# A change to a kernel

A Trainium2 kernel in raw Bass. Each change is traced through the code before it is run; then its result is given, and at the end why.

## The inputs

From the reference program:

~~~python
D_MODEL = 2048
BATCH = 1
SEQ = 256
DEPTH = 1
PLE_DIM = 256
MIX_WIDTH = D_MODEL
HG_KEY = 128
HG_VAL = 128
HG_WIDTH = MIX_WIDTH // 2
HG_HEADS = HG_WIDTH // HG_KEY
ATT_HEAD_DIM = 128
ATT_WIDTH = MIX_WIDTH - HG_WIDTH
ATT_HEADS = ATT_WIDTH // ATT_HEAD_DIM
DILATED_BRANCHES = ((128, 1), (512, 4), (2048, 16))
ATT_BLOCK = 128
CHUNK = 64
D_FF = 5632
CONV_WIDTH = 3
EPS = 1e-6
IN_SIZES = (HG_WIDTH, HG_WIDTH, HG_WIDTH, HG_WIDTH, ATT_WIDTH, ATT_WIDTH, ATT_WIDTH)
IN_COLS = sum(IN_SIZES)
Q_BLOCK = 128
MIX_WIDTH_2 = D_MODEL
DIFF_HEADS = 4
DIFF_QK_DIM = 128
DIFF_V_DIM = 2 * DIFF_QK_DIM
DIFF_WIDTH = DIFF_HEADS * DIFF_V_DIM
GMLP_CHUNK = 128
GMLP_GROUPS = 8
GMLP_GROUP_DIM = 128
GMLP_WIDTH = GMLP_GROUPS * GMLP_GROUP_DIM
IN_DIM = 3 * DIFF_HEADS * 2 * DIFF_QK_DIM // 2 * 2 // 2 * 1 + 0
IN_DIM = 2 * (DIFF_HEADS * 2 * DIFF_QK_DIM) + DIFF_WIDTH + 2 * GMLP_WIDTH
NUM_BUCKETS = 32
MAX_DISTANCE = 128
FFN_HIDDEN = ((8 * D_MODEL // 3 + 255) // 256) * 256
def setup_inputs(seed=0):
    out = dict(first_inputs(seed))
    for name, value in second_inputs(seed + 1).items():
        if name != "x":
            out[name + "_2"] = value
    return out
def setup_inputs(seed=0):
    import zlib
    import numpy as np
    out = dict(_drawn_inputs(seed))
    spreads = {}
    factors = {'conv_b': 2.922,
     'ffn_norm_g_2': 2.906,
     'lambda_q1_2': 5.532,
     'lambda_k2_2': 64.0,
     'subln_g_2': 3.622,
     'gmlp_ln_g_2': 5.632,
     'gmlp_ln_b_2': 23.254,
     'gmlp_b_2': 4.703}
    for name, (base, spread) in spreads.items():
        noise = np.random.default_rng([zlib.crc32(name.encode()), seed]).standard_normal(out[name].shape)
        drawn = base * np.exp(spread * noise) if base else spread * noise
        out[name] = __import__('jax').numpy.asarray(drawn.astype(out[name].dtype))
    for name, factor in factors.items():
        out[name] = (out[name] * factor).astype(out[name].dtype)
    return out
~~~

## The kernel

This version passes the check below. Parts that the changes do not touch are left out, as marked.

~~~python
import itertools
from contextlib import ExitStack
import concourse.bass as bass
import numpy as np
from concourse import mybir
ALU = mybir.AluOpType
ACT = mybir.ActivationFunctionType
AX = mybir.AxisListType
F32 = mybir.dt.float32
F32R = mybir.dt.float32r
U32 = mybir.dt.uint32
P = 128
S = 256
D = 2048
KT = D // P
# ... lines 16 to 18 left out
HH = 8
# ... lines 20 to 22 left out
OUT_ORDER = (2, 3, 0, 1)
# ... lines 24 to 48 left out
RAW = 4
# ... lines 50 to 64 left out
def stream_plan():
    plan, chunk, group, used = {}, 0, 0, [0] * RAW
    last = [None] * RAW
    for name, iters, body, per in PHASES:
# ... lines 69 to 76 left out
        plan[name] = dict(iters=iters, body=body, per=per, chunk=chunk, group=group,
                          used=list(used), uses=uses, back=back)
        chunk += iters * body
        group += 2 * IN1_ROWS if name == "in1" else 6 if name == "in2" else iters * 2 if name in COLUMN_PHASES else 0
        used = [u + iters * n for u, n in zip(used, uses)]
    return plan
def two_blocks_program(nc: bass.Bass, t: dict, out: bass.AP):
    plan = stream_plan()
    ctx = ExitStack()
    with ctx:
# ... lines 87 to 89 left out
        def sem(name):
            if name not in sems:
                sems[name] = ctx.enter_context(nc.semaphore(name))
            return sems[name]
# ... lines 94 to 104 left out
        ident = sb("ident", [P, P])
# ... lines 106 to 109 left out
        with nc.sbuf_tensor("ff", [P, 16, S], F32) as ff:
            pass
        ff_place = sb("ff_place", [P, 12, S])
        p_x = sb("p_x", [P, 2, 2 * S], F32R)
        ff_sum = [ff[:, 4 * i:4 * i + 4, :] for i in range(2)]
        ff_out = [ff[:, 4 * i + 8:4 * i + 12, :] for i in range(2)]
        eps = sb("eps", [P, 1])
        stat = sb("stat", [P, 64])
        lam = sb("lam", [P, 8])
        tok = sb("tok", [P, 90])
        lb = sb("lb", [P, 4 * HH])
# ... lines 121 to 126 stand in the diff
        col = {}
        at = 0
        for rows in ROW_TILES:
# ... lines 130 to 136 left out
        def xw(a, n):
            return xa_work[:, a:a + n]
        def ffw(a, n):
            return ff[:, :, :].rearrange("p k t -> p (k t)")[:, a:a + n]
        def tiles(ap):
            return ap.rearrange("p (k t) -> p k t", t=S)
# ... lines 143 to 159 left out
        hg_k = ffw(0, 2048)
# ... lines 161 to 166 left out
        y_rows = {"out1": gw(14336, 4096).rearrange("p (a c) -> p a c", a=2),
                  "down1": xw(4096, 4096).rearrange("p (a c) -> p a c", a=2)}
        final_rows = gw(14336, 4096).rearrange("p (a c) -> p a c", a=2)
        gain_row = {"out1": gw(12288, 2048), "down1": ffw(0, 2048), "out": gw(12288, 2048)}
        square_out = {"out1": gw(4096, 1024), "down1": ffw(2048, 1024), "up": gw(5120, 1024), "in2": gw(8192, 1024),
                      "glu": gw(10240, 1024), "out": gw(10240, 1024)}
        glu_gate, glu_rows = [ap.rearrange("p (a c) -> p a c", a=2) for ap in (ffw(2048, 1024), ffw(0, 1024))]
        block_turned, staged = ffw(3072, 1024), ffw(1024, 1024)
        query_rows, query_turned = ffw(2048, 1024).rearrange("p (a c) -> p a c", a=2), ffw(3072, 1024)
        h_turned = {"in2": xw(4096, 1024), "glu": gw(14336, 1024), "pg2": xw(6144, 1024)}
        h_staged = {"in2": xw(5120, 1024), "glu": gw(15360, 1024), "pg2": xw(7168, 1024)}
# ... lines 178 to 180 left out
        sigmoids = {"pg1": [ffw(0, 1024), ffw(1024, 1024)], "pg2": [gw(8192, 1024), gw(9216, 1024)]}
        pe_out = {"pe1": gw(8192, 4096), "pe2": gw(10240, 4096)}
        pe_back = {"pe1": xw(0, 4096), "pe2": ffw(0, 4096)}
# ... lines 184 to 190 left out
        def block_columns(turned, a):
            return turned.rearrange("p (j a k r) -> p a k j r", j=4, a=2, r=32)[:, a]
        def staged_half(blocks, a):
            return blocks.rearrange("p (i a k r) -> p a k i r", i=4, a=2, r=32)[:, a]
# ... lines 195 to 200 left out
        def in_blocks(ap):
            return ap.rearrange("p k (i r) -> p k i r", r=32)
        def turn_bank(q):
            return 4 + 2 * (q % 2)
        bias = gw(10240, 1024).rearrange("p (h k) -> p h k", h=4)
# ... lines 206 to 212 stand in the diff
        ln_rows = [ffw(2048, 1024), ffw(3072, 1024)]
        in2_tok = gw(4096, 2048).rearrange("p (a h e) -> p a h e", a=2, h=4)
        vn_tok = gw(8192, 2048).rearrange("p (a n c) -> p a n c", a=2, c=P)
        spatial_out = gw(6144, 2048)
        factor_u = [xw(4608 + 1024 * n, 1024) for n in range(2)]
        diff_rows = ffw(0, 2048)
        lam_in = gw(5376, 512)
        p0 = gw(8192, 1024).rearrange("p (n k) -> p n k", n=8)
        p1 = ffw(2048, 2048).rearrange("p (n k) -> p n k", n=8)
        pt_att = gw(9216, 3072)
        av_tok = gw(12288, 2048).rearrange("p (n e) -> p n e", e=P)
        d0 = xw(0, 1024).rearrange("p (n k) -> p n k", n=8)
        d1 = xw(1024, 2048).rearrange("p (n k) -> p n k", n=8)
        def row_source(name):
            src = t["conv_w"][0, int(name[-1])] if name[:-1] == "conv_w" else \
                t[name] if name == "final_norm_g_2" else t[name][0]
            return src.rearrange("(n c) -> n c", c=P)
        g_high = g[:, FT - KT:FT, :]
        FACTORS = {"in1": ("ln_mix_pre", xa), "out1": (None, g), "up": ("ln_ffn_pre", xa), "pg1": (None, g),
# ... lines 232 to 235 left out
        def chunk_no(ph, i, j):
            return plan[ph]["chunk"] + i * plan[ph]["body"] + j
        def iterations(eng, ph, body, peel=0, unroll=False, tail=0):
            n = plan[ph]["iters"]
            if unroll or n - peel - tail < 2:
# ... lines 241 to 249 left out
        def steps(by_iteration):
            return lambda i: by_iteration[i]() if isinstance(i, int) and i in by_iteration else None
        def positions(by_chunk):
            return {j: steps({c // 8: f for c, f in by_chunk.items() if c % 8 == j}) for j in range(8)}
# ... lines 254 to 256 left out
        def _(sp):
            def weight(w, k0, nk, c0, n):
                return w.rearrange("(k p) n -> p k n", p=P)[:, k0:k0 + nk, bass.ds(c0, n)]
            def load(ph, i, j, src, peeled=True):
# ... lines 261 to 268 left out
                sp.dma_start(raw[s][:, :].rearrange("p (k n) -> p k n", k=k), src).then_inc(sem(f"raw_landed{s}"), 16)
            def columns(ph, mats, width, kts=KT, at=None, order=None, peel=0, column=None, after=None):
                def body(i):
                    for j in range(plan[ph]["body"]):
                        if at and j in at:
                            at[j](i)
                        if ph == "in1" and isinstance(i, int) and i == 0 and j < RAW:
                            continue
                        gr, q = divmod(j, kts // 4)
                        w = mats[gr]
                        if order:
                            q = order[q]
                        load(ph, i, j, weight(w[0], 4 * q, 4, (column(i) if column else i * width) + w[1], 512), peel > 0)
                    if after:
                        after(i)
                iterations(sp, ph, body, peel=peel, unroll=order is not None)
# ... lines 285 to 313 left out
            def block_column(dram, j):
                return bass.AP(dram.tensor, dram.offset + 256 * j, [[1024, 32], [32 * 1024, 4], [1, 256]])
            def block_rows(ap, j):
                return ap[32 * j:32 * (j + 1), :].rearrange("p (i m) -> p i m", i=4)
# ... lines 318 to 325 left out
            def take_queries(n):
                def take(i):
                    if i == 3 + n // 2:
# ... lines 329 to 331 left out
                        for j in range(4):
                            sp.dma_start(block_rows(query_blocks[n], j), block_column(up_turned_dram, j)).then_inc(sem("blocks_loaded"), 16)
# ... lines 334 to 336 left out
            columns("in1", [(t["w_in"][0], 0), (t["w_in"][0], 512)], 1024, peel=7,
                    at={1: both(put_queries(0), put_queries(2)), 2: both(take_queries(0), take_queries(2)),
                        5: both(put_queries(1), put_queries(3)), 6: both(take_queries(1), take_queries(3))},
                    column=lambda i: 1024 * IN1_ORDER[i], after=lambda i: store_bias() if i == 0 else None)
            def load_row(name, src):
                sp.dma_start(gain_row[name], src.broadcast_to([P, D])).then_inc(sem("gain_row_landed"), 16)
            def load_down_row(i):
                sp.wait_ge(sem("up_low"), plan["up"]["iters"])
                load_row("down1", t["ln_ffn_post"])
            def load_final_row(i):
# ... lines 347 to 356 stand in the diff
                sp.wait_ge(sem("pe_read"), 4 * no)
                sp.dma_start(embeds_dram[no - 1], pe_out[ph]).then_inc(sem("pe_stored"), 16)
            def take_back(ph):
                no = int(ph[-1])
                sp.wait_ge(sem("pe_stored"), 16 * no)
                sp.dma_start(pe_back[ph], embeds_dram[no - 1]).then_inc(sem("pe_loaded"), 16)
            def take_first(i):
                sp.wait_ge(sem("chunks_multiplied"), plan["down1"]["chunk"])
                take_back("pe1")
            def take_second(i):
                sp.wait_ge(sem("glu_low"), plan["glu"]["iters"])
# ... lines 368 to 371 left out
            def take_blocks(n):
                sp.wait_ge(sem("blocks_stored"), n * 16 + 16 * BEFORE_GLU)
                for j in range(4):
                    sp.dma_start(block_rows(staged, j), block_column(turned_dram, j)).then_inc(sem("blocks_loaded"), 16)
# ... lines 376 to 378 left out
            def take_up_blocks(i, gr):
                sp.wait_ge(sem("blocks_stored"), i * 32 + (16 * gr + 16 + 16 * IN1_TURNS))
                for j in range(4):
                    sp.dma_start(block_rows(up_staged, j), block_column(up_turned_dram, j)).then_inc(sem("blocks_loaded"), 16)
# ... lines 383 to 390 left out
            def take_h(i):
                sp.wait_ge(sem("up_summed1"), plan["up"]["iters"])
# ... lines 393 to 401 left out
            def take_h_blocks(ph, q):
                sp.wait_ge(sem("blocks_stored"), 16 * (h_block_no(ph, q) + 1))
                if q:
                    sp.wait_ge(sem("factor_ready"), FACTOR[ph] + q)
                for j in range(4):
                    sp.dma_start(block_rows(h_staged[ph], j), block_column(up_turned_dram, j)).then_inc(sem("blocks_loaded"), 16)
            def at_step(n, f):
                return lambda i: f() if i == n else None
# ... lines 410 to 416 stand in the diff
                        5: earlier(lambda i: put_up_blocks(i - 1, 1)), 6: put_h},
                    after=lambda i: put_away("pe1") if isinstance(i, int) and i == 0 else None)
            w = t["w_down"][0]
# ... lines 420 to 426 stand in the diff
                    peel=1,
                    at={2: at_step(1, lambda: put_h_blocks("in2", 0)), 3: at_step(1, lambda: take_h_blocks("in2", 0)),
# ... lines 429 to 431 left out
            for hd in range(4):
                skew = bass.AP(bias_dram.tensor, bias_dram.offset + hd * 512, [[1, P], [1, S]])
# ... lines 434 to 440 left out
            columns("in2", [(t["w_in_2"][0], 0), (t["w_in_2"][0], 512)], 1024, peel=5,
                    column=lambda i: 1024 * IN2_ORDER[i])
            columns("out2", [(t["w_out_2"][0], 0), (t["w_out_2"][0], 512)], 1024, peel=2,
                    at={1: at_step(1, lambda: put_h_blocks("glu", 0)), 2: at_step(1, lambda: take_h_blocks("glu", 0)),
                        5: at_step(1, lambda: put_h_blocks("glu", 1)), 6: at_step(1, lambda: take_h_blocks("glu", 1))})
            columns("glu", [(t["ffn_w1_2"][0], 0), (t["ffn_w3_2"][0], 0)], 512, peel=2,
                    at={6: earlier(put_blocks), 7: earlier(take_blocks)})
            w = t["ffn_w2_2"][0]
            columns("down2", [(w, 0), (w, 512)], 1024, kts=FT,
                    at={6: lambda i: put_blocks(plan["glu"]["iters"]), 7: lambda i: take_blocks(plan["glu"]["iters"]),
                        8: take_second,
                        16: lambda i: put_h_blocks("pg2", 0), 17: lambda i: take_h_blocks("pg2", 0)})
            columns("down2b", [(w, 1024), (w, 1536)], 1024, kts=FT,
                    at={5: lambda i: put_h_blocks("pg2", 1), 6: lambda i: take_h_blocks("pg2", 1),
                        16: lambda i: put_h_blocks("pg2", 2), 17: lambda i: take_h_blocks("pg2", 2)})
            columns("pg2", [(t["pl_w_gate_2"][0], 0), (t["pl_w_gate_2"][0], 512)], 1024, at={6: load_final_row}, peel=2)
# ... lines 457 to 461 left out
        def bank(n, k=1):
            return ps[:, n:n + k, :].rearrange("p b c -> p (b c)")
# ... lines 464 to 480 left out
        def _(pool):
# ... lines 482 to 520 left out
            def up_products(i):
# ... lines 522 to 526 left out
                pool.tensor_tensor(g[:, bass.ds(i * 4, 4), S:2 * S], ff_sum[1][:, :, :],
                                   g[:, bass.ds(i * 4, 4), 0:S].bitcast(F32), ALU.subtract).then_inc(sem("up_low"), 1)
# ... lines 529 to 550 left out
        def _(act):
            A = nc.scalar.activation
            def high(ph, i, j):
# ... lines 554 to 561 left out
                A(w_hi[j % SPLIT][:, :], raw[s][:, :], ACT.Copy).then_inc(sem("w_hi_ready"), 1)
            def root_table(cell=63):
# ... lines 564 to 585 left out
            def turned_high(ph, q):
                gain, x = FACTORS[ph]
                act.wait_ge(sem("turned"), TURNED[ph] + q + 1)
                src = bank(turn_bank(q), 2)
# ... lines 590 to 604 left out
            def high_part(x, q, src):
                A(x[:, 4 * q:4 * q + 4, 0:S], src, ACT.Copy).then_inc(sem("factor_high"), 1)
            def first(f):
                return lambda i: f() if isinstance(i, int) and i == 0 else None
            def stream(ph, at=None, peel=0, unroll=False, tail=0, started=False, late=False):
                at = at or {}
                last = ph == NPH[-1]
                final = (plan[ph]["iters"] - 1, plan[ph]["body"] - 1)
                def body(i):
                    for j in range(plan[ph]["body"]):
                        if not (last and i == plan[ph]["iters"] - 1 and j + SPLIT >= plan[ph]["body"]) \
                                and not (late and (i, j) == final) and not (started and isinstance(i, int) and i == 0 and j == 0):
                            high(ph, i, j + SPLIT)
                        if j in at:
                            at[j](i)
                iterations(act, ph, body, peel=peel, unroll=last or unroll, tail=tail)
# ... lines 621 to 628 left out
            A(stat[:, 12:13], eps[:, 0:1], ACT.Copy).then_inc(sem("table_loaded"), 1)
# ... lines 630 to 635 left out
            def x_square(a):
                for landed in ("x_first_landed", "x_landed0", "x_landed1", "x_landed2"):
                    act.wait_ge(sem(landed), 32)
                A(ffw(a * D, D), x_in[:, a * D:(a + 1) * D], ACT.Square, accum_out=tok[:, a:a + 1]).then_inc(sem("x_squared"), 1)
# ... lines 640 to 646 left out
            A(w_hi[0][:, 0:1024], raw[0][:, 0:1024], ACT.Copy).then_inc(sem("first_half_high"), 1)
# ... lines 648 to 650 left out
            A(w_hi[0][:, 1024:2048], raw[0][:, 1024:2048], ACT.Copy).then_inc(sem("w_hi_ready"), 1)
# ... lines 652 to 663 left out
            def gate_sigmoid():
                act.wait_ge(sem("banks_read"), 2)
                A(z[:, 2048:4096], z[:, 2048:4096], ACT.Sigmoid).then_inc(sem("f_sigmoid"), 1)
            def query_silu():
                act.wait_ge(sem("banks_read"), 4)
# ... lines 669 to 693 left out
            def probabilities(rows_, c):
                act.wait_ge(sem("att_inverse"), 1)
                for n in range(8):
                    A(rows_[:, n, :], rows_[:, n, :], ACT.Copy, scale=stat[:, c + n:c + n + 1]).then_inc(sem("att_probs"), 1)
            def turned_probabilities(n, at, b):
                act.wait_ge(sem("att_transposed"), n)
                A(pt_att[:, at:at + 1024], bank(b, 2), ACT.Copy).then_inc(sem("att_probs_copied"), 1)
# ... lines 701 to 713 left out
            def hgrn_high(q):
                act.wait_ge(sem("hg_turned"), q + 1)
                for k in range(4):
                    last = A(g[:, 4 * q + k, 0:S], bank(4 + 2 * q, 2)[:, k * S:(k + 1) * S], ACT.Copy,
                             scale=c_of("hgrn_norm", 4 * q + k, 1))
                last.then_inc(sem("factor_high"), 1)
            stream("in1", unroll=True, at=positions({
# ... lines 721 to 735 left out
                35: lambda: rows(4, 12288, 0, ACT.Copy),
                slot(7) + 1: lambda: decay(7),
                39: lambda: rows(5, 12288, 1, ACT.Copy),
                40: lambda: exponentials(1, p1),
                42: lambda: exponentials(2, p0),
                43: lambda: rows(6, 4096, 0, ACT.Copy),
# ... lines 742 to 744 left out
                47: lambda: rows(7, 4096, 1, ACT.Copy),
# ... lines 746 to 749 left out
                53: head_roots,
                55: lambda: (rows(9, 6144, 1, ACT.Silu), hgrn_high(0))}))
# ... lines 752 to 759 stand in the diff
                    act.wait_ge(sem("embed_half"), 2 * (no - 1) + n // 2 + 1)
                else:
                    act.wait_ge(sem("chunks_multiplied"), chunk_no(ph, 0, n // 2) + 1)
                A(pe_out[ph][:, 1024 * n:1024 * (n + 1)], bank(2 * (n % 2), 2), ACT.Copy).then_inc(sem("pe_read"), 1)
# ... lines 764 to 771 stand in the diff
            high("out1", 1, 9)
            embed_group("pe1", 0)
            embed_group("pe1", 1)
# ... lines 775 to 786 left out
            def up_evacuation(i, gr):
# ... lines 788 to 793 left out
                for a in range(2):
                    last = A(up_rows[:, a, :], bank(2 * gr + a), ACT.Copy, scale=tok[:, NORMS["up"] + 12 + a:NORMS["up"] + 13 + a])
                last.then_inc(sem("up_rows"), 1)
            def up_columns(i, gr):
                act.wait_ge(sem("blocks_loaded"), i * 128 + (64 * gr + 64 + 64 * IN1_TURNS))
                if not (isinstance(i, int) and i == 0):
                    act.wait_ge(*((sem("up_low"), i) if gr else (sem("up_conv0"), i * 8)))
                for a in range(2):
                    last = A(in_blocks(ff_sum[gr][:, :, a * P:(a + 1) * P]), staged_half(up_staged, a), ACT.Copy)
                last.then_inc(sem(f"up_summed{gr}"), 1)
            def affine(ph, gr):
                def f(i):
# ... lines 806 to 808 left out
                    for n in range(4):
                        c = i * 4 + (44 * gr + n)
                        A(ff_out[gr][:, n, :], ff_sum[gr][:, n, :], ACT.Identity,
                          bias=cols[:, bass.ds(c + col["conv_b"], 1)],
                          scale=cols[:, bass.ds(c + col["conv_w2"], 1)]).then_inc(sem(f"{ph}_tap{gr}"), 1)
                return f
            def gelu_gate(i):
                act.wait_ge(sem("up_conv0"), i * 8 + 8)
                A(ff_out[0][:, :, :], ff_out[0][:, :, :], ACT.Gelu_apprx_tanh).then_inc(sem("up_gate_ready"), 1)
# ... lines 818 to 825 left out
            def glu_high(i):
                act.wait_ge(sem("blocks_loaded"), i * 64 + 64 * (BEFORE_GLU + 1))
                for a in range(2):
                    last = A(in_blocks(g[:, bass.ds(i * 4, 4), a * P:(a + 1) * P]), staged_half(staged, a), ACT.Copy)
                last.then_inc(sem("glu_high"), 1)
            def product_high(i):
                act.wait_ge(sem("up_product"), i + 1)
                A(g[:, bass.ds(i * 4, 4), 0:S], ff_sum[1][:, :, :], ACT.Copy).then_inc(sem("up_high"), 1)
# ... lines 834 to 844 left out
            stream("up", {0: lambda i: (first(lambda: token_roots("up"))(i), earlier(affine("up", 0))(i), earlier(product_high_stored, 2)(i)),
# ... lines 846 to 848 left out
            ups = plan["up"]["iters"]
            stream("down1", unroll=True, at={
                0: lambda i: (affine("up", 0)(ups - 1), product_high(ups - 2)),
# ... lines 852 to 858 stand in the diff
                10: lambda i: mixed_square("down1", 2, 0, done("down1b", 0, 10), HALVES["down1b"] + 1),
                20: lambda i: root_table()})
            mixed_square("down1", 3, 1, done("down1b", 0, 21), HALVES["down1b"] + 2)
            token_roots("down1")
# ... lines 863 to 879 left out
            stream("pg1", unroll=True, started=True, late=True, at={
                0: steps({1: lambda: (row_squares("in2", 1), staged_high("in2", 0))}),
                3: lambda i: sigmoid("pg1", 2 * i),
                4: lambda i: (row_squares("in2", 2 * i), steps({1: lambda: staged_high("in2", 1)})(i)),
                5: steps({1: lambda: turned_high("in2", 2)}),
                7: steps({0: lambda: sigmoid("pg1", 1)})})
            sigmoid("pg1", 3)
            high("pg1", 1, 9)
            def masks_turned():
                act.wait_ge(sem("ws_transposed"), 1)
                A(gw(11264, 1024), bank(0, 2), ACT.Copy).then_inc(sem("ws_ready"), 1)
                act.wait_ge(sem("bias_flipped"), 1)
                A(gw(10240, 1024), bank(2, 2), ACT.Copy).then_inc(sem("bias_flipped"), 1)
# ... lines 893 to 898 left out
            def diff_values(gr):
                act.wait_ge(sem("chunks_multiplied"), done("in2", 3, 4 * gr + 3))
                for a in range(2):
                    last = A(gw(4096 + 1024 * a + 512 * gr, 512), bank(2 * gr + a), ACT.Copy,
# ... lines 903 to 916 left out
            def factor_gelu(gr):
                act.wait_ge(sem("banks_read"), plan["in2"]["group"] + 5 + gr)
# ... lines 919 to 922 left out
            def map_copies():
                act.wait_ge(sem("diff_transposed"), 1)
                A(xw(3072, 1536), bank(4, 3), ACT.Copy).then_inc(sem("diff_probs_copied"), 1)
# ... lines 926 to 978 left out
            def last_sigmoid(a):
                A(sigmoids["pg2"][1][:, 512 * a:512 * (a + 1)], bank(2 + a), ACT.Sigmoid).then_inc(sem("last_sigmoid"), 1)
                root_table(60 + a)
# ... lines 982 to 999 left out
            A(o, o, ACT.Copy, scale=tok[:, NORMS["out"] + 13:NORMS["out"] + 14]).then_inc(sem("out_rows"), 1)
# ... lines 1001 to 1003 left out
        def _(pe):
            mm = nc.tensor.matmul
            def turn(ph, q):
# ... lines 1007 to 1012 left out
                for k in range(4):
                    for a in range(2):
                        last = nc.tensor.transpose(bank(turn_bank(q), 2)[:, k * S + a * P:k * S + (a + 1) * P],
                                                   h_rows[:, a, (4 * q + k) * P:(4 * q + k + 1) * P],
                                                   mirror if a and ph == "in1" else ident[:, :])
                last.then_inc(sem("turned"), 1)
            def spread_scale(ph):
                pe.wait_ge(sem("scale_diagonal"), SPREAD[ph])
                for a in range(2):
                    last = mm(bank(7)[:, a * P:(a + 1) * P], ones[:, :], part[:, a * P:(a + 1) * P], start=True, stop=True)
# ... lines 1023 to 1036 stand in the diff
                return mm(ps[:, 4 * gr + n, 0:S], lo[:, k, w], x[:, 0:S], start=False, stop=end)
            def by_narrow_columns(gr, n, k, x, hi, lo, begin, end):
                w = slice(n * P, (n + 1) * P)
# ... lines 1040 to 1055 left out
            def group_free(ph, i, gr):
                first_groups = plan[ph]["group"]
                if ph == "in1":
# ... lines 1059 to 1063 left out
                    elif n:
                        pe.wait_ge(sem("banks_read"), n - 1)
                elif ph == "out1":
# ... lines 1067 to 1074 left out
                elif ph == "down1":
                    pe.wait_ge(sem("up_rows"), plan["up"]["iters"] * 2 + (gr - 1))
# ... lines 1077 to 1093 left out
                elif ph == "out2":
                    pe.wait_ge(sem("banks_read"), first_groups + gr - 1)
                elif ph == "in2" and i == 2:
                    pe.wait_ge(sem("banks_read"), first_groups + 3)
# ... lines 1098 to 1101 left out
                else:
                    pe.wait_ge(sem("banks_read"), first_groups + i * 2 + (gr - 1))
# ... lines 1104 to 1116 left out
            def stream(ph, x, ready=None, order=None, at=None, middle=None, tail=0, peel=0, unroll=False, inside=None):
# ... lines 1118 to 1182 left out
            def embedding(ph, after, turned):
                no = int(ph[-1])
                pe.wait_ge(sem("p_ready"), no)
# ... lines 1186 to 1283 left out
            def turn_probabilities(n):
# ... lines 1285 to 1293 left out
                for k in range(8):
                    src = p0[:, k, :] if n == 2 else p1[:, k, n * P:(n + 1) * P]
# ... lines 1296 to 1307 left out
            def recurrent_rows():
                pe.wait_ge(sem("factor_ready"), FACTOR["out1"] + 2)
# ... lines 1310 to 1317 left out
            def turn_recurrent(q):
                pe.wait_ge(sem("hg_gated"), q + 1)
                for k in range(4):
                    for a in range(2):
                        last = nc.tensor.transpose(bank(4 + 2 * q, 2)[:, k * S + a * P:k * S + (a + 1) * P],
                                                   hg_rows[:, 1024 * a + (4 * q + k) * P:1024 * a + (4 * q + k + 1) * P],
                                                   mirror if a else ident[:, :])
                last.then_inc(sem("hg_turned"), 1)
            stream("in1", xa, ("factor_ready", 0), unroll=True,
# ... lines 1327 to 1336 left out
                slot(6) + 4: lambda: (level(6), attention_scores(1)),
                slot(7) + 4: lambda: (level(7), attention_scores(2)),
                46: lambda: (turn_probabilities(0), turn_probabilities(1)),
# ... lines 1340 to 1350 stand in the diff
                   inside={(0, 2): lambda: turn("pg1", 2), (1, 0): lambda: turn("pg1", 3)},
                   at={6: steps({1: lambda: turn("in2", 2)})})
            G = plan["in2"]["group"]
            def turn_masks():
                pe.wait_ge(sem("banks_read"), G + 1)
                pe.wait_ge(sem("ws_masked"), 1)
                for n in range(8):
                    last = nc.tensor.transpose(bank(0, 2)[:, n * P:(n + 1) * P], ws_in[:, n, :], ident[:, :])
# ... lines 1359 to 1367 left out
            def late_maps():
                pe.wait_ge(sem("banks_read"), G + 4)
# ... lines 1370 to 1374 left out
            def transpose_maps():
                pe.wait_ge(sem("diff_probs"), 1)
                for n in range(12):
                    hd = n % 4
                    src = d0[:, 2 * hd, :] if n < 4 else d1[:, 2 * hd, (n // 4 - 1) * P:(n // 4) * P]
                    last = nc.tensor.transpose(bank(4, 3)[:, n * P:(n + 1) * P], src, ident[:, :])
# ... lines 1381 to 1389 left out
            def diff_attend():
                pe.wait_ge(sem("spatial_copied"), 1)
                pe.wait_ge(sem("rows_read"), 14)
                ptd = xw(3072, 1536).rearrange("p (n q) -> p n q", q=P)
# ... lines 1394 to 1423 left out
        def _(dve):
# ... lines 1425 to 1430 left out
            def low(ph, i, j):
# ... lines 1432 to 1435 left out
                V.tensor_tensor(w_lo[j % SPLIT][:, :], raw[j % RAW][:, :], w_hi[j % SPLIT][:, :].bitcast(F32),
                                ALU.subtract).then_inc(sem("w_lo_ready"), 1)
# ... lines 1438 to 1446 left out
            def scale_diagonal(at, second=None):
                for a in range(2):
                    order = second if a and second is not None else ident[:, :]
# ... lines 1450 to 1462 left out
            def mixed_gains(name, n, gr):
# ... lines 1464 to 1468 left out
                dve.wait_ge(sem("mixed_squared"), 8 * (name == "down1") + 8)
                token_sums(name)
            def mixed_add(name, q):
                dve.wait_ge(sem("mixed_read"), 4 * (name == "down1") + q + 1)
# ... lines 1473 to 1479 left out
            def turned_low(ph, q):
                gain, x = FACTORS[ph]
                src = tiles(bank(turn_bank(q), 2))
# ... lines 1483 to 1514 left out
            def low_part(x, q, src):
                highs[0] += 1
                dve.wait_ge(sem("factor_high"), highs[0])
                V.tensor_tensor(x[:, 4 * q:4 * q + 4, S:2 * S], src, x[:, 4 * q:4 * q + 4, 0:S].bitcast(F32),
                                ALU.subtract).then_inc(sem("factor_ready"), 1)
            def first(f):
                return lambda i: f() if isinstance(i, int) and i == 0 else None
            def stream(ph, evac=None, peel=0, at=None, unroll=False, tail=0, started=False, before=None, early=False):
                pl = plan[ph]
                last = ph == NPH[-1]
                per = pl["per"]
                at = at or {}
                def skipped(i, j):
                    late = {"out1": 1, "down1b": 1}.get(ph, 0)
                    return isinstance(i, int) and (i == pl["iters"] - 1 and j >= pl["body"] - late
                                                   or started and i == 0 and j == 0)
                def begun(i, j):
                    return ph == "in1" and isinstance(i, int) and i == 0 and j < 2
                def body(i):
                    for j in range(pl["body"]):
                        if before and j in before:
                            before[j](i)
                        if early and j % per == per - 1:
                            dve.wait_ge(sem("chunks_multiplied"), chunk_no(ph, i, j) + 1)
                            evac(i, j // per)
                        if not (last and i == pl["iters"] - 1 and j + SPLIT >= pl["body"]):
                            if not skipped(i, j) and not begun(i, j):
                                low(ph, i, j + SPLIT)
                        if j in at:
                            at[j](i)
                        if evac and not early and j % per == per - 1 and not (last and (i, j) == (pl["iters"] - 1, pl["body"] - 1)):
                            dve.wait_ge(sem("chunks_multiplied"), chunk_no(ph, i, j) + 1)
                            evac(i, j // per)
                iterations(dve, ph, body, peel=peel, unroll=last or unroll, tail=tail)
# ... lines 1549 to 1572 left out
            def first_difference(half, ready, done_):
                c = slice(1024 * half, 1024 * (half + 1))
                dve.wait_ge(sem(ready), 1)
                V.tensor_tensor(w_lo[0][:, c], raw[0][:, c], w_hi[0][:, c].bitcast(F32), ALU.subtract).then_inc(sem(done_), 1)
# ... lines 1577 to 1593 left out
            def x_scale():
# ... lines 1595 to 1599 left out
                V.tensor_tensor(lb[:, 0:8], c_of("lb_logits", 0, 8), c_of("lb_logits", 0, 8), ALU.subtract).then_inc(sem("lb_centered"), 1)
# ... lines 1601 to 1614 left out
            def evac_second(i, gr):
# ... lines 1616 to 1618 left out
                src = tiles(bank(2 * gr, 2))
                if i < 2:
                    sum_halves(gr, dst).then_inc(sem("groups_summed"), 1)
                    dve.wait_ge(sem("groups_summed"), 2 * i + gr + 5)
                    src = dst
                V.tensor_tensor(dst, src, over_tiles(scale[:, :], 4), ALU.mult).then_inc(sem("banks_read"), 1)
# ... lines 1625 to 1631 left out
            def evac_first(i, gr, late=False):
                if i in (2, 3):
                    turn_queries(2 * i + gr - 4)
                if i < IN1_ROWS and ((i, gr) != (1, 1) or late):
# ... lines 1636 to 1639 left out
                    src = dst if i < 2 else tiles(bank(2 * gr, 2))
                    V.tensor_tensor(dst, src, over_tiles(scale[:, :], 4), ALU.mult).then_inc(sem("banks_read"), 1)
# ... lines 1642 to 1672 left out
            def relative(l):
# ... lines 1674 to 1696 left out
                if m == CHUNK:
# ... lines 1698 to 1701 left out
                    V.tensor_tensor(mirrored[:, :, 0, :], sums[:, :, 0, CHUNK:CHUNK + 1].broadcast_to([P, HH, CHUNK]),
                                    sums[:, :, 0, 0:CHUNK], ALU.subtract).then_inc(sem("level_rel"), 1)
# ... lines 1704 to 1709 left out
                V.tensor_tensor(block_half(chunks, m, 0), ref, s_late, ALU.subtract).then_inc(sem("level_rel"), 1)
# ... lines 1711 to 1732 left out
            def merge(l):
# ... lines 1734 to 1739 left out
                for a in range(2):
                    mask = level_mask[:, l - 1, a, :].rearrange("p (o b m) -> p o b m", o=1, m=m).broadcast_to([P, HH, 64 // m, m])
                    src = bank(4, 2).rearrange("p (n a b m) -> p n a b m", n=HH, a=2, m=m)[:, :, a, :, :]
# ... lines 1743 to 1783 left out
            def hgrn_low(q):
                gained_low(g, q, bank(4 + 2 * q, 2).rearrange("p (k t) -> p k t", t=S), "hgrn_norm")
            stream("in1", evac_first, unroll=True, at=positions({
# ... lines 1787 to 1824 left out
                50: attention_low,
                53: normed_rows,
                54: lambda: gate_rows(0),
# ... lines 1828 to 1837 stand in the diff
            mixed_add("out1", 1)
            turned_low("up", 0)
            low("pe1", 0, SPLIT)
            turned_low("up", 1)
            mixed_add("out1", 2)
            mixed_add("out1", 3)
# ... lines 1844 to 1858 left out
            def turn_up(i, gr):
# ... lines 1860 to 1864 left out
                for a in range(2):
                    last = V.transpose(block_columns(up_block_turned, a), up_rows[:, a, :].rearrange("p (k j c) -> p k j c", k=4, c=32))
                last.then_inc(sem("blocks_turned"), 1)
            def convolve(i, gr, tap):
                for n in range(4):
                    if tap == 1:
                        dve.wait_ge(sem(f"up_tap{gr}"), i * 4 + (n + 1))
                    else:
                        dve.wait_ge(sem(f"up_conv{gr}"), i * 8 + (n + 1))
                    c = i * 4 + (44 * gr + n + col[f"conv_w{2 - tap}"])
                    V.scalar_tensor_tensor(ff_out[gr][:, n, tap:S], ff_sum[gr][:, n, 0:S - tap], cols[:, bass.ds(c, 1)],
                                           ff_out[gr][:, n, tap:S], ALU.mult, ALU.add).then_inc(sem(f"up_conv{gr}"), 1)
            def earlier_tap(gr, tap):
                return lambda i: None if isinstance(i, int) and i == 0 else convolve(i - 1, gr, tap)
            stream("up", turn_up, peel=1, started=True,
                   at={0: first(lambda: row_sums("up")), 1: lambda i: (first(lambda: norm_scale("up"))(i), earlier_tap(0, 1)(i)),
                       2: earlier_tap(0, 2), 4: earlier_tap(1, 1), 5: earlier_tap(1, 2)})
# ... lines 1882 to 1888 stand in the diff
            low("down1b", 0, 23)
            mixed_add("down1", 1)
            turned_low("pg1", 0)
            low("pe2", 0, SPLIT)
            turned_low("pg1", 1)
            mixed_add("down1", 2)
            mixed_add("down1", 3)
# ... lines 1896 to 1907 left out
            stream("pg1", lambda i, gr: gate("pg1", 2 * i + gr), unroll=True, started=True,
                   at={0: steps({1: lambda: turn_h("in2", 1)}), 1: steps({1: lambda: staged_low("in2", 0)}),
                       4: steps({0: lambda: turn_h("in2", 0), 1: lambda: staged_low("in2", 1)}), 5: steps({1: lambda: turned_low("in2", 2)})})
            dve.wait_ge(sem("lam_exp"), 1)
            then(V.tensor_tensor(lam[:, 4:5], lam[:, 3:4], lam[:, 2:3], ALU.subtract))
# ... lines 1913 to 1941 left out
            def masked_maps(n, rows, b, w):
                dve.wait_ge(sem("diff_scores"), n + 1)
                dve.wait_ge(sem("bias_masked"), 1)
                src = bank(b, w // 64).rearrange("p (h m k) -> p h m k", m=2, k=w)
# ... lines 1946 to 2090 left out
~~~

## The check

Each version is built for the chip and then run in the instruction-level simulator with its race detector on. The run must end, and the outputs must be finite and agree with the reference within bounds. A version can fail by a data race, a semaphore race, a deadlock, NaN or inf, wrong values, a read of memory that it has not written, or a refusal by the build. The simulator fills memory that was never written with NaN and refuses most reads of bytes that still belong to an earlier tile. The race detector takes semaphore waits and drains, with what follows from them, as order. Queue order serves between TensorE's matmuls and transposes, except in the row-tile case below; on another engine it does not order a compute instruction's write after an earlier compute instruction's read, whatever the distance. It also counts as data races, when nothing orders them, two engines on one PSUM bank and 32-partition quadrant, reads included; two matmuls from different row tiles of one tiling mode into one bank and quadrant; and two Pool instructions in which different Q7 cores both read or both write the same 16 partitions, the cores being counted from each operand's start partition. A wait on an engine's compute instruction covers its earlier compute instructions. Most reads of SBUF or PSUM bytes last written under another tensor's name are refused, padding included.

## Change 1, to the kernel above

~~~diff
--- before.py
+++ after.py
@@ -121,6 +121,7 @@
         ps = ctx.enter_context(nc.psum_tensor("ps", [P, 8, 512], F32))
         embeds_dram = nc.dram_tensor("embeds", (2, P, 4096), F32, kind="Internal").ap()
         up_turned_dram = nc.dram_tensor("up_turned_rows", (P, 1024), F32, kind="Internal").ap()
+        p_dram = nc.dram_tensor("p_turned_rows", (P, 512), F32, kind="Internal").ap()
         h_dram = nc.dram_tensor("h_rows", (3, P, 1024), F32, kind="Internal").ap()
         turned_dram = nc.dram_tensor("turned_rows", (P, 1024), F32, kind="Internal").ap()
         bias_dram = nc.dram_tensor("bias_rows", (4, 512), F32, kind="Internal").ap()
@@ -206,7 +207,7 @@
         ws_t = gw(11264, 1024).rearrange("p (n i) -> p n i", n=8)
         ws_in = gw(12288, 1024).rearrange("p (n j) -> p n j", n=8)
         bs_row = gw(13312, 1024)
-        p_in = ff_out[0][:, 0:2, :].rearrange("p a d -> p (a d)")
+        p_turned, p_in = ffw(3072, 512), ffw(3584, 512)
         bias_row = gw(4736, 512)
         rb_in = gw(5248, 32)
         flip = xw(6656, P)
@@ -347,10 +348,19 @@
                 if i == 0:
                     sp.wait_ge(sem("chunks_multiplied"), plan["pg2"]["chunk"])
                     load_row("out", t["final_norm_g_2"].rearrange("(o d) -> o d", o=1))
+            def put_p(n):
+                sp.wait_ge(sem("p_turned"), n)
+                sp.dma_start(p_dram, p_turned).then_inc(sem("p_landed"), 16)
+            def take_p(n):
+                sp.wait_ge(sem("p_landed"), 96 * n - 64)
+                for j in range(4):
+                    column = bass.AP(p_dram.tensor, p_dram.offset + P * j, [[512, 32], [32 * 512, 4], [1, P]])
+                    sp.dma_start(block_rows(p_in, j), column).then_inc(sem("p_landed"), 16)
             def load_p(src):
                 sp.dma_start(p_in.rearrange("p (a d) -> p a d", a=2), src).then_inc(sem("p_landed"), 16)
             def load_second_p(i):
                 sp.wait_ge(sem("up_product"), plan["up"]["iters"])
+                sp.wait_ge(sem("p_landed"), 96)
                 load_p(t["p_2"][0, 0].rearrange("(a p) d -> p a d", p=P))
             def put_away(ph):
                 no = int(ph[-1])
@@ -410,7 +420,8 @@
             sp.wait_ge(sem("att_out"), 1)
             load_p(t["p"][0, 0].rearrange("(a p) d -> p a d", p=P))
             load_row("out1", t["ln_mix_post"])
-            columns("out1", [(t["w_out"][0], 0), (t["w_out"][0], 512)], 1024, order=OUT_ORDER)
+            columns("out1", [(t["w_out"][0], 0), (t["w_out"][0], 512)], 1024, order=OUT_ORDER,
+                    at={7: lambda i: put_p(1) if i == 0 else None, 0: lambda i: take_p(1) if i == 1 else None})
             embedding("pe1", t["w_pe"][0])
             columns("up", [(t["w_up"][0], 0), (t["w_up"][0], FF)], 512, peel=2,
                     at={1: earlier(lambda i: put_up_blocks(i - 1, 0)), 2: earlier(lambda i: take_up_blocks(i - 1, 0)),
@@ -420,7 +431,8 @@
             columns("down1", [(w, 0), (w, 512)], 1024, kts=FT,
                     at={1: lambda i: put_up_blocks(plan["up"]["iters"] - 1, 0), 2: lambda i: take_up_blocks(plan["up"]["iters"] - 1, 0),
                         5: lambda i: put_up_blocks(plan["up"]["iters"] - 1, 1), 6: lambda i: take_up_blocks(plan["up"]["iters"] - 1, 1),
-                        9: take_h, 11: load_second_p, 13: load_down_row, 14: take_first})
+                        9: take_h, 11: load_second_p, 13: load_down_row, 14: take_first,
+                        19: lambda i: put_p(2), 20: lambda i: take_p(2)})
             columns("down1b", [(w, 1024), (w, 1536)], 1024, kts=FT)
             embedding("pe2", t["pl_w_up_2"][0])
             columns("pg1", [(t["w_pg"][0], 0), (t["w_pg"][0], 512)], 1024,
@@ -752,8 +764,10 @@
             def done(ph, i, j):
                 return chunk_no(ph, i, j) + 1
             def embed(n):
-                act.wait_ge(sem("p_transposed"), n)
-                A(p_x[:, :, 0:S], tiles(bank(7)), ACT.Copy).then_inc(sem("p_high"), 1)
+                act.wait_ge(sem("p_landed"), 96 * n)
+                for a in range(2):
+                    last = A(in_blocks(p_x[:, :, a * P:(a + 1) * P]), staged_half(p_in, a), ACT.Copy)
+                last.then_inc(sem("p_high"), 1)
             def embed_group(ph, n):
                 no = int(ph[-1])
                 if n % 2 == 0:
@@ -764,8 +778,7 @@
             stream("out1", unroll=True, late=True, at={
                 0: steps({0: lambda: hgrn_high(1)}),
                 3: lambda i: mixed_square("out1", 2 * i, 0, done("out1", i, 3), HALVES["out1"] + 2 * i + 1),
-                5: steps({0: lambda: embed(1)}),
-                6: steps({1: root_table}),
+                6: steps({0: lambda: embed(1), 1: root_table}),
                 7: steps({0: lambda: mixed_square("out1", 1, 1, done("out1", 0, 7), HALVES["out1"] + 2)})})
             mixed_square("out1", 3, 1, done("out1", 1, 7), HALVES["out1"] + 4)
             token_roots("out1")
@@ -852,7 +865,7 @@
                 2: lambda i: second_values(ups - 1),
                 3: lambda i: gelu_gate(ups - 1),
                 6: lambda i: product_high(ups - 1),
-                9: lambda i: embed(2),
+                18: lambda i: embed(2),
                 10: lambda i: mixed_square("down1", 0, 0, done("down1", 0, 10), HALVES["down1"] + 1),
                 21: lambda i: mixed_square("down1", 1, 1, done("down1", 0, 21), HALVES["down1"] + 2)})
             stream("down1b", unroll=True, late=True, at={
@@ -1023,14 +1036,6 @@
                 if ph == "in1":
                     last = mm(bank(7)[:, S:S + 1], mirror, tok[:, 5:6], start=True, stop=True)
                 last.then_inc(sem("scale_spread"), 1)
-            def transpose_p(ph, n):
-                pe.wait_ge(sem("p_landed"), 16 * n)
-                pe.wait_ge(sem("banks_read"), plan[ph]["group"])
-                for k in range(2):
-                    for a in range(2):
-                        last = nc.tensor.transpose(bank(7)[:, k * S + a * P:k * S + (a + 1) * P],
-                                                   p_in[:, a * S + k * P:a * S + (k + 1) * P], ident[:, :])
-                last.then_inc(sem("p_transposed"), 1)
             def by_columns(gr, n, k, x, hi, lo, begin, end):
                 w = slice(n * P, (n + 1) * P)
                 mm(ps[:, 4 * gr + n, :], hi[:, k, w], x, start=begin, stop=False)
@@ -1340,11 +1345,11 @@
                 52: recurrent_rows}))
             stream("out1", g, ("factor_ready", FACTOR["out1"]), order=(4, 5, 0, 1), unroll=True,
                    middle={0: steps({0: lambda: turn_recurrent(0)})},
-                   at={1: steps({0: lambda: turn_recurrent(1)}), 4: steps({0: lambda: transpose_p("out1", 1)})})
+                   at={1: steps({0: lambda: turn_recurrent(1)})})
             embedding("pe1", 3, "up")
             stream("up", xa, ("factor_ready", FACTOR["up"]), peel=1,
                    inside={(0, 2): lambda: turn("up", 2), (1, 0): lambda: turn("up", 3)})
-            stream("down1", g, ("up_low", 0), unroll=True, at={9: lambda i: transpose_p("down1", 2)})
+            stream("down1", g, ("up_low", 0), unroll=True)
             stream("down1b", g, ("up_low", 0), unroll=True)
             embedding("pe2", 7, "pg1")
             stream("pg1", g, ("factor_ready", FACTOR["pg1"]), unroll=True,
@@ -1828,10 +1833,17 @@
                 55: lambda: (gate_rows(1), hgrn_low(0))}))
             def embed_parts(n):
                 dve.wait_ge(sem("p_high"), n)
-                V.tensor_tensor(p_x[:, :, S:2 * S], tiles(bank(7)), p_x[:, :, 0:S].bitcast(F32), ALU.subtract)\
-                    .then_inc(sem("p_ready"), 1)
+                for a in range(2):
+                    last = V.tensor_tensor(in_blocks(p_x[:, :, S + a * P:S + (a + 1) * P]), staged_half(p_in, a),
+                                           in_blocks(p_x[:, :, a * P:(a + 1) * P].bitcast(F32)), ALU.subtract)
+                last.then_inc(sem("p_ready"), 1)
+            def turn_p(n):
+                dve.wait_ge(sem("p_landed"), 96 * n - 80)
+                for a in range(2):
+                    last = V.transpose(block_columns(p_turned, a), p_in[:, a * S:(a + 1) * S].rearrange("p (k j c) -> p k j c", k=2, c=32))
+                last.then_inc(sem("p_turned"), 1)
             stream("out1", lambda i, gr: mixed_gains("out1", 2 * i + gr, gr), unroll=True,
-                   at={0: steps({0: lambda: hgrn_low(1)}), 6: steps({0: lambda: embed_parts(1)})})
+                   at={0: steps({0: lambda: hgrn_low(1)}), 1: steps({0: lambda: turn_p(1)}), 6: steps({0: lambda: embed_parts(1)})})
             inverse_roots("out1")
             mixed_add("out1", 0)
             low("out1", 1, 9)
@@ -1882,7 +1894,7 @@
             ups = plan["up"]["iters"]
             stream("down1", lambda i, gr: mixed_gains("down1", gr, gr), unroll=True,
                    at={1: lambda i: convolve(ups - 1, 0, 1), 2: lambda i: convolve(ups - 1, 0, 2), 3: lambda i: convolve(ups - 1, 1, 1),
-                       4: lambda i: convolve(ups - 1, 1, 2), 10: lambda i: embed_parts(2)})
+                       4: lambda i: convolve(ups - 1, 1, 2), 12: lambda i: turn_p(2), 18: lambda i: embed_parts(2)})
             stream("down1b", lambda i, gr: mixed_gains("down1", 2 + gr, gr), unroll=True)
             inverse_roots("down1")
             mixed_add("down1", 0)
~~~

### Trace

1. The hunks, in order.
- New Internal DRAM tensor `p_dram` (P, 512).
- `p_in` moves from `ff_out[0][:, 0:2, :]`, words 2048..2559 of `ff`, to `ffw(3584, 512)`. New `p_turned = ffw(3072, 512)`.
- SP: new `put_p` and `take_p` on `p_turned` and `p_landed`; `load_second_p` gains `wait_ge(p_landed, 96)`.
- SP out1: `put_p(1)` at j=7, i=0; `take_p(1)` at j=0, i=1.
- SP down1: `put_p(2)` at 19, `take_p(2)` at 20.
- ACT: `embed` reads `p_in` instead of bank 7. Its places become out1 j=6 and down1 j=18.
- PE: `transpose_p` and its two calls go, with waits on `p_landed` and `banks_read`.
- DVE: `embed_parts` reads `p_in`; `turn_p` is added at out1 j=1 and down1 j=12.

2. Do the counts of `p_landed` agree? `load_p` gives 16; `turn_p(1)` waits 96-80 = 16. `put_p(1)` gives 32 and `take_p(1)` waits 96-64 = 32. Four DMAs give 96, which `embed(1)` awaits. The second load, behind the wait for 96, gives 112 = 192-80. The put gives 128 = 192-64, and four DMAs give 192 = `96 * 2`. Every wait asks for the full total of the DMAs issued so far, so no partial count of a later DMA can meet it.

3. Can SP, ACT and DVE block each other? The pair `high("out1", 1, 9)` for the step left out by `late` gives SPLIT = 2.
- Out1: SP has issued chunks 0..6 when `put_p(1)` waits for `p_turned`. DVE reaches `turn_p(1)` after `low(out1, 0, 3)`, already loaded. ACT at j=6 first does `high` of chunk 8, whose load follows `take_p(1)` on SP; that take needs only 32.
- Down1: DVE at 12 needs chunk 14, and SP waits for it at 19. ACT at 18 needs chunk 20, loaded right after `take_p(2)`.
No cycle appears.

4. Is the turning algebra right? `block_columns(p_turned, a)` splits 512 as j=4, a=2, k=2, r=32, giving [128, 2, 4, 32]. The input `p_in[:, a*S:(a+1)*S]` with k=2, c=32 has j=4, the same shape. The 32x32 blocks leave, at partition 32i+c, word (j,a,k,r), the element of token 128a+32i+r, feature 128k+32j+c. The take reads rows 32i+c, columns 128j..128j+127, into partition 32j+c at word 128i. `staged_half(p_in, a)` then gives [128, 2, 4, 32] in order k, i, r, and `in_blocks(p_x[:, :, a*P:(a+1)*P])` has that shape. Feature lands on the partition and token on the column, as the transposes had it. All operands are F32 or F32R in SBUF, and the transpose is in 32x32 blocks as the Trainium skill's VectorE page describes.

5. Does overwriting `p_in` by the take race with `turn_p`? `put_p` waits `p_turned >= n`, incremented by the last transpose, and `take_p` follows the put. Closed.

6. Which bytes are `ffw(3072, 1024)`? The allocation reads:
`with nc.sbuf_tensor("ff", [P, 16, S], F32) as ff: pass`, then `ff_place = sb("ff_place", [P, 12, S])`, then `p_x = sb("p_x", [P, 2, 2 * S], F32R)`.
`ff` is released at once, so its 16384 bytes per partition are handed out again. `ff_place` takes 12 * 256 * 4 = 12288 bytes, words 0..3071. `p_x` takes 2 * 512 * 4 = 4096 bytes, exactly words 3072..4095. The body of `sb` is left out, but the sizes add up to 16384 and the name `ff_place` has no other purpose than holding the place. `p_x` therefore lies on `ff_out[1]`.
In the version before, `p_in` at words 2048..2559 was clear of `p_x`. Now `p_turned` is `p_x[:, 0, :]` and `p_in` is `p_x[:, 1, :]`.

7. Does `embed(1)` survive that overlap? Local words of `p_in` are 0..511, and `p_x[:, 1, w]` is local word w.
- a=0 reads local words 128i + 32k + r. For k=0 it writes `p_x[:, 0, 0:128]`, in the dead `p_turned`. For k=1 it reads 32..63, 160..191, 288..319, 416..447 and writes local 0..127 under the name `p_x`. In stream order those writes stay behind its own reads.
- a=1 reads 128i + 64 + 32k + r. For i=0 that is local words 64..127. These were just written by a=0: they hold k=1, i=2 and i=3 of the high part, not token block (i=0, a=1).
The source is read as `p_in`, under the name `ff`, while its last writer named it `p_x`. The check refuses such a read. Nothing between the two instructions of `for a in range(2)` restores the bytes.

8. Are there further faults at the same place? No wait stands between the two ACT copies. The second reads what the first wrote, and it writes local 128..255 where the first read 128..159 and 160..191. The Trainium skill's VectorE page measures a same-engine read after write as unsafe, a ScalarE case included, and the check's detector gives no order to a write after an earlier read. So these are unordered too. `embed_parts` would then read a `p_in` whose first 256 words are gone, and its low half overwrites local 256..511. Even with order, the values would be wrong.

9. Could anything fail earlier than `embed(1)`? `load_p` writes words 3584..4095 after `att_out`, as the old load did at 2048; both ranges lie in the attention's `p1 = ffw(2048, 2048)`. `turn_p(1)` writes words 3072..3583 after `p_landed` 16, so behind the same event. `put_p`, `take_p` and the first copy's read all use bytes written under `ff`. Whether an unseen buffer shares words 3072..4095 at that moment is left out.

10. Remaining places. Removing `transpose_p` frees bank 7 and leaves no waiter on `p_transposed`. The old reads and writes of `p_x` by PE against `embed(2)` stay ordered: ACT at down1 j=10 waits `chunks_multiplied` past pe1. `load_second_p` follows all `up_product`, so the `ff_out[1]` reads are over. `square_out["down1"]` at words 2048..3071 no longer meets `p_in`. These close.

11. Weighing: semaphore totals, progress and index algebra hold. The relocated `p_in` lies inside `p_x`, the destination of the copy that reads it. The second copy of `embed(1)` must read words 64..127 of `p_in` that the first wrote as `p_x`, on every schedule. The forecast is a refused read of bytes belonging to another tensor; the unordered ACT pair at the same instruction is the nearest rival, and wrong values come behind both.

Verdict before the run: it reads memory that it has not written, or goes out of bounds (chance of passing: 4 in 100).

### Result

The version failed with a data race.

~~~text
RaceCondition: Single-core race (core 0)
READ(ff) without proper synchronization with prior op WRITE(p_x) which is Activation instruction #192, but this READ is only synchronized with Activation instructions through #189.
Prior Instruction I-1620 : ACT Activation wait:S[p_landed]>=96 out=[dt.float32r@p_x_set:[[1024, 128], [512, 2], [1, 128]]] in=[dt.float32@ff_set+3584:[[4096, 128], [32, 2], [128, 4], [1, 32]], 0, 1, 0] func=ActivationFunctionType.Copy 
Current Instruction I-1621 : ACT Activation out=[dt.float32r@p_x_set+128:[[1024, 128], [512, 2], [1, 128]]] in=[dt.float32@ff_set+3648:[[4096, 128], [32, 2], [128, 4], [1, 32]], 0, 1, 0] func=ActivationFunctionType.Copy  update:S[p_high]++1
~~~

## Trying a fix

Step 8 found this race, on the overlap of steps 6 and 7: I-1621 reads `ff` from word 3584+64 = 3648 while Activation #192, I-1620, wrote `p_x`. `p_in` needs words outside `p_x`: the old 2048 first, `xw(5120, 512)` second, since `square_out["down1"]` takes 2048..3071.

~~~diff
--- before.py
+++ after.py
@@ -208,5 +208,5 @@
         ws_in = gw(12288, 1024).rearrange("p (n j) -> p n j", n=8)
         bs_row = gw(13312, 1024)
-        p_turned, p_in = ffw(3072, 512), ffw(3584, 512)
+        p_turned, p_in = ffw(3072, 512), (ffw(2048, 512), xw(5120, 512))
         bias_row = gw(4736, 512)
         rb_in = gw(5248, 32)
@@ -356,11 +356,11 @@
                 for j in range(4):
                     column = bass.AP(p_dram.tensor, p_dram.offset + P * j, [[512, 32], [32 * 512, 4], [1, P]])
-                    sp.dma_start(block_rows(p_in, j), column).then_inc(sem("p_landed"), 16)
-            def load_p(src):
-                sp.dma_start(p_in.rearrange("p (a d) -> p a d", a=2), src).then_inc(sem("p_landed"), 16)
+                    sp.dma_start(block_rows(p_in[n - 1], j), column).then_inc(sem("p_landed"), 16)
+            def load_p(n, src):
+                sp.dma_start(p_in[n - 1].rearrange("p (a d) -> p a d", a=2), src).then_inc(sem("p_landed"), 16)
             def load_second_p(i):
                 sp.wait_ge(sem("up_product"), plan["up"]["iters"])
                 sp.wait_ge(sem("p_landed"), 96)
-                load_p(t["p_2"][0, 0].rearrange("(a p) d -> p a d", p=P))
+                load_p(2, t["p_2"][0, 0].rearrange("(a p) d -> p a d", p=P))
             def put_away(ph):
                 no = int(ph[-1])
@@ -419,5 +419,5 @@
                 return lambda i: f() if i == n else None
             sp.wait_ge(sem("att_out"), 1)
-            load_p(t["p"][0, 0].rearrange("(a p) d -> p a d", p=P))
+            load_p(1, t["p"][0, 0].rearrange("(a p) d -> p a d", p=P))
             load_row("out1", t["ln_mix_post"])
             columns("out1", [(t["w_out"][0], 0), (t["w_out"][0], 512)], 1024, order=OUT_ORDER,
@@ -767,5 +767,5 @@
                 act.wait_ge(sem("p_landed"), 96 * n)
                 for a in range(2):
-                    last = A(in_blocks(p_x[:, :, a * P:(a + 1) * P]), staged_half(p_in, a), ACT.Copy)
+                    last = A(in_blocks(p_x[:, :, a * P:(a + 1) * P]), staged_half(p_in[n - 1], a), ACT.Copy)
                 last.then_inc(sem("p_high"), 1)
             def embed_group(ph, n):
@@ -1835,5 +1835,5 @@
                 dve.wait_ge(sem("p_high"), n)
                 for a in range(2):
-                    last = V.tensor_tensor(in_blocks(p_x[:, :, S + a * P:S + (a + 1) * P]), staged_half(p_in, a),
+                    last = V.tensor_tensor(in_blocks(p_x[:, :, S + a * P:S + (a + 1) * P]), staged_half(p_in[n - 1], a),
                                            in_blocks(p_x[:, :, a * P:(a + 1) * P].bitcast(F32)), ALU.subtract)
                 last.then_inc(sem("p_ready"), 1)
@@ -1841,5 +1841,5 @@
                 dve.wait_ge(sem("p_landed"), 96 * n - 80)
                 for a in range(2):
-                    last = V.transpose(block_columns(p_turned, a), p_in[:, a * S:(a + 1) * S].rearrange("p (k j c) -> p k j c", k=2, c=32))
+                    last = V.transpose(block_columns(p_turned, a), p_in[n - 1][:, a * S:(a + 1) * S].rearrange("p (k j c) -> p k j c", k=2, c=32))
                 last.then_inc(sem("p_turned"), 1)
             stream("out1", lambda i, gr: mixed_gains("out1", 2 * i + gr, gr), unroll=True,
~~~

No source of `embed` or `embed_parts` lies in `p_x` any more. `p_turned` stays there, but `p_landed` 96 and 192 put its store before the overwrite. Words 5120..5631 of `xa_work` belong to `y_rows["down1"]`, row half a=0, columns 1024..1535, likely first written in `down1b`; `up_product` puts the load after the last use as `xa`. The risk is a left-out user of those words during `down1`. Semaphore totals are unchanged, so a pass is likely. Chance of passing: 77 in 100.

The patched version passed the check.

The pass bears out the overlap; the patched version was not run on a chip. The patch cures the race: `p_in` leaves `p_x`, no wait is added, and only 512 more words of `xa_work` are taken. That they are free rested partly on left-out lines. The forecast's "No source of `embed` or `embed_parts` lies in `p_x`" is false: `embed_parts` still subtracts `p_x[:, :, a * P:(a + 1) * P]`, as intended.

## Why change 1 failed

The deciding rule is the check's: only waits and drains, with what follows from them, give order on this engine. The message applies it to a read after a write between two instructions of one queue.

Before the change one copy read bank 7, and `p_in` lay clear of `p_x`, so nothing rested on that order.

A chip would be expected to give wrong values too (not run). Whatever the second copy reads, the copies overwrite the first 256 words of `p_in`, and `embed_parts`, after `p_high`, subtracts from those bytes.

The trace in hindsight. Steps 6 and 7 found the overlap, and step 8 named the reported pair. Step 11 then ranked it second, behind "a refused read of bytes belonging to another tensor". Steps 7 and 11 counted the ownership refusal as certain ("on every schedule"), and step 11 assumed that it would be met before the race detector spoke. The statement of the check gives no such precedence.

What could be seen before the run is that the pair is unordered: `embed` waits once on `p_landed`, then issues both copies, with `then_inc` only on the last. Step 7's "were just written by a=0" takes a landed write for granted, which step 8 itself denies. The missing order holds on every schedule.

The wrong bytes that step 8 foresaw in `embed_parts` are a second fault of the same overlap. The patched version lacks it, because neither `p_in` buffer lies in `p_x`. The word counts of steps 4, 6 and 7 recount correctly. Step 10 speaks of writes of `p_x` by PE; TensorE has no SBUF write port, so PE only reads `p_x`, and the writes are those of ACT and DVE. This slip does not bear on the fault.

To carry over. When a buffer moves inside a released tensor whose space was handed out again, add up the later allocations and compare words with each copy's destination. If of two copies on one such engine, with no wait or drain between them, one reads bytes that the other writes, forecast a race, whether the bytes go by one name or by two; an ownership refusal across names is a further possibility.
